# A change to a kernel

A Trainium2 kernel in Tile. Each change is traced through the code before it is run; then its result is given, and at the end why.

## The inputs

From the reference program:

~~~python
D_MODEL = 1024
BATCH = 1
SEQ = 1024
DEPTH = 1
N_MEM = 256
RWKV_HEAD = 64
RWKV_WIDTH = D_MODEL
RWKV_HEADS = RWKV_WIDTH // RWKV_HEAD
DECAY_LORA = 64
AAA_LORA = 64
VRES_LORA = 32
RWKV_GN_EPS = 64e-5
CONV_WIDTH = D_MODEL
CONV_KERNEL = 31
LN_EPS = 1e-5
MEM_HEADS = 4
MEM_WIDTH = D_MODEL
MEM_HEAD_DIM = MEM_WIDTH // MEM_HEADS
N_BRANCH = 3
RMS_EPS = 1e-6
SHIFT_SIZES = (RWKV_WIDTH, RWKV_WIDTH, RWKV_WIDTH, DECAY_LORA, AAA_LORA)
REST_SIZES = (RWKV_WIDTH, 2 * CONV_WIDTH, CONV_WIDTH, MEM_WIDTH, MEM_WIDTH, N_BRANCH * D_MODEL)
RWKV_SHIFT = sum(SHIFT_SIZES)
N_IN = RWKV_SHIFT + sum(REST_SIZES)
_first_inputs = first_inputs
_narrow_inputs = first_inputs
DEPTH_2 = 2
GLA_HEADS = 4
GLA_DK = 32
GLA_DV = 64
GLA_RANK = 16
GLA_GATE_TEMP = 16.0
DIFF_HEADS = 4
DIFF_HD = 64
DIFF_DV = 2 * DIFF_HD
HGRN_HEADS = 4
HGRN_DK = 64
HGRN_DV = 64
CHUNK = 16
Q_BLOCK = 128
ROPE_THETA = 10000.0
EPS = 1e-6
F_FLOOR = 1e-30
GLA_W = GLA_HEADS * GLA_DV
IN_W = sum(IN_SIZES)
def setup_inputs(seed=0):
    out = dict(first_inputs(seed))
    for name, value in second_inputs(seed + 1).items():
        if name != "x":
            out[name + "_2"] = value
    return out
def setup_inputs(seed=0):
    import zlib
    import numpy as np
    out = dict(_drawn_inputs(seed))
    spreads = {}
    factors = {'norm_pre_2': 2.986,
     'norm_post_2': 6.221,
     'gla_wa2_fwd_2': 7.369,
     'gla_ba_fwd_2': 8.0,
     'gla_wa2_bwd_2': 7.09,
     'gla_ba_bwd_2': 8.0,
     'gla_norm_2': 8.0,
     'diff_lq1_2': 8.0,
     'diff_lk1_2': 8.0,
     'diff_lq2_2': 6.663,
     'diff_lk2_2': 8.0,
     'diff_norm_2': 8.0,
     'hgrn_lb_logits_2': 7.618,
     'hgrn_norm_2': 8.0}
    for name, (base, spread) in spreads.items():
        noise = np.random.default_rng([zlib.crc32(name.encode()), seed]).standard_normal(out[name].shape)
        drawn = base * np.exp(spread * noise) if base else spread * noise
        out[name] = __import__('jax').numpy.asarray(drawn.astype(out[name].dtype))
    for name, factor in factors.items():
        out[name] = (out[name] * factor).astype(out[name].dtype)
    return out
~~~

## The kernel

This version passes the check below. Parts that the changes do not touch are left out, as marked.

~~~python
import math
from collections import deque
from contextlib import ExitStack, nullcontext
import numpy as np
import concourse.bass as bass
import concourse.tile as tile
from concourse import mybir
F32 = mybir.dt.float32
R32 = mybir.dt.float32r
BF16 = mybir.dt.bfloat16
U8 = mybir.dt.uint8
AF = mybir.ActivationFunctionType
ALU = mybir.AluOpType
AX = mybir.AxisListType
PSUM = bass.MemoryType.PSUM
DRAM = bass.MemoryType.DRAM
# ... lines 17 to 26 stand in the diff
PREP_AT = (9, 11, 13, 15, 17, 19)
KAP = math.exp(-0.5)
_VECS = [("g_norm", 8), ("mu_shift", 25), ("w0", 8), ("a0", 8), ("k_k", 8), ("k_a", 8), ("r_k", 8),
         ("gn_g", 8), ("gn_b", 8), ("b_glu", 16), ("b_dw", 8), ("ln_g", 8), ("ln_b", 8),
         ("b_proj_conv", 8), ("g_mem_norm", 8), ("g_final", 8), ("norm_pre_2", 16), ("norm_post_2", 16)]
VOFF, _o = {}, 0
for _n, _w in _VECS:
    VOFF[_n] = _o
    _o += _w
for _n, _w in [("w_dw", 248), ("gla_ba_f", 2), ("gla_ba_b", 2), ("gla_norm", 2), ("diff_norm", 2),
               ("hgrn_norm", 2), ("lb", 4), ("lq", 2), ("lk", 2)]:
# ... lines 38 to 63 left out
_MASKS = np.ascontiguousarray(np.concatenate([_C.pop(f"blk{h}") for h in (1, 2, 4, 8, 16, 32)], axis=1).astype(np.float32))
# ... lines 65 to 69 left out
def _rope():
# ... lines 71 to 74 left out
    fr = p % 16 + 16 * (p // 32)
    sg = np.where(p % 32 < 16, -1.0, 1.0)
    return np.ascontiguousarray(np.stack([np.cos(ang)[fr], sg[:, None] * np.sin(ang)[fr]], 1).astype(np.float32))
def pack(inp):
    f = np.ascontiguousarray
    A = {}
    A["consts"] = f(np.concatenate([a for a in _C.values()], axis=1).astype(np.float32))
# ... lines 82 to 94 left out
    for n, w in _VECS:
        cols.append(inp[n].reshape(w, 128).T)
    cols.append(inp["w_dw"][0].reshape(31, 8, 128).transpose(2, 1, 0).reshape(128, 248))
    gh = (np.array([0, 2, 1, 3])[:, None] * 32 + np.arange(32)[None, :]).reshape(-1)
    cols.append(inp["gla_ba_fwd_2"][:, gh].T)
    cols.append(inp["gla_ba_bwd_2"][:, gh].T)
    cols.append(np.concatenate([inp["gla_norm_2"]] * 2, axis=1).T)
    cols.append(inp["diff_norm_2"].T)
    cols.append(np.concatenate([inp["hgrn_norm_2"]] * 2, axis=1).T)
    cols.append(inp["hgrn_lb_logits_2"].reshape(4, 128).T)
    cols.append(np.concatenate([inp["diff_lq1_2"], inp["diff_lq2_2"]], axis=1).T)
    cols.append(np.concatenate([inp["diff_lk1_2"], inp["diff_lk2_2"]], axis=1).T)
    A["vecs"] = f(np.concatenate(cols, axis=1))
# ... lines 108 to 124 left out
GQ, GK, GV, GG, DQ, DK, DV, DG, HQ, HZF, HZB, HI, HG = 0, 1, 2, 4, 6, 10, 14, 18, 22, 24, 26, 28, 30
class Stream:
    def __init__(self, tc, items):
        self.tc, self.q, self.g = tc, deque(items), None
    def burst(self, n=1):
        while n and (self.g or self.q):
            if self.g is None:
                self.g = self.q.popleft()()
            if self.g is None or next(self.g, True):
                self.g = None
            else:
                n -= 1
    def feed(self, n, late=0):
        with self.tc.high_priority(offset=-late):
            while n > 0 and (self.g or self.q):
                if self.g is None:
                    self.g = self.q.popleft()()
                for _ in self.g or ():
                    pass
                self.g = None
                n -= 1
    def reach(self, left):
        while len(self.q) > left or (len(self.q) == left and self.g):
            self.burst()
class Kern:
    def __init__(self, tc, A, out):
        self.tc, self.nc, self.A, self.out = tc, tc.nc, A, out
        self.pinned, self.one_table, self.wlo_g, self.step = False, None, False, 4
        self.D = {}
# ... lines 154 to 161 left out
    def act(self, out, in_, func=AF.Copy, **kw):
        with self.tc.issue_after(self.one_table) if self.one_table and func in (AF.Ln, AF.Exp) else nullcontext():
            self.nc.scalar.activation(out=out, in_=in_, func=func, **kw)
    def tt(self, out, a, b, op, eng=None):
        (eng or self.nc.vector).tensor_tensor(out=out, in0=a, in1=b, op=op)
    def mul(self, out, a, b, eng=None):
        self.tt(out, a, b, ALU.mult, eng)
    def stt(self, out, a, s, b, op0, op1):
        self.nc.vector.scalar_tensor_tensor(out=out, in0=a, scalar=s, in1=b, op0=op0, op1=op1)
    def ts(self, out, a, s1, s2, op0=ALU.mult, op1=ALU.add, eng=None):
        (eng or self.nc.vector).tensor_scalar(out=out, in0=a, scalar1=s1, scalar2=s2, op0=op0, op1=op1)
    def lo(self, out, src, hi, eng=None):
        self.tt(out, src, hi.bitcast(F32), ALU.subtract, eng)
    def put(self, o, sl, src, eng=None):
        self.act(o[0][:, sl], src)
        self.lo(o[1][:, sl], src, o[0][:, sl], eng)
    def wtile(self, src, ks=range(8), keep=None):
        wp, r = self.wp, []
        for k in range(0, 8, 4):
# ... lines 181 to 183 left out
            raw = wp.tile([128, 4, 128], F32, tag="wraw", name="wraw", bufs=2)
            self.nc.sync.dma_start(out=raw, in_=src[:, k:k + 4])
            hi, lo = (wp.tile([128, 4, 128], R32, tag=t, name=t) if keep is None else keep(f"{t}{k}") for t in ("whi", "wlo"))
            self.act(hi, raw)
            self.lo(lo, raw, hi, self.nc.gpsimd if k and self.wlo_g else None)
            r += [(hi[:, i], lo[:, i]) for i in range(4)]
        return r
    def mm3(self, ps, w, act, sl, ks=range(8), ends=None):
        first, last = (0, 7) if ends is None else ends
        for k in ks:
            (hi, lo), (ah, al) = w[k], act[k]
            for i, (l, r) in enumerate(((hi, ah), (hi, al), (lo, ah))):
                self.mm(ps, l, r[:, sl], k == first and i == 0, k == last and i == 2)
    def pin(self, ins):
        if self.pinned:
            self.tc.keep_in_program_order(ins)
    def mm(self, out, lhsT, rhs, start=True, stop=True):
        self.pin(self.nc.tensor.matmul(out, lhsT=lhsT, rhs=rhs, start=start, stop=stop))
    def tr(self, out, in_):
        self.pin(self.nc.tensor.transpose(out, in_, self.C("ident")))
    def mm2(self, out, lhsT, rhs, start=True, stop=True):
        for h in HEADS:
            self.mm(out[h], lhsT[h], rhs[h], start, stop)
    def build(self, upto=("rwkv", "comb", "layer0", "out0", "layer1", "out1")):
        nc, tc = self.nc, self.tc
        with ExitStack() as es:
            self.cp = es.enter_context(self.tpool(name="cp", bufs=1))
            self.wp = es.enter_context(self.tpool(name="wp", bufs=3))
            self.dr = es.enter_context(self.tpool(name="dr", bufs=1, space=DRAM))
            self.const = self.cp.tile([128, NCONST], F32, name="const")
# ... lines 214 to 221 stand in the diff
            self.oka = self.derived("k_a", 0, 8, -1.0, 1.0)
            self.hbg = self.derived("b_glu", 8, 8, 0.5, 0.0)
            self.hln = self.derived("ln_g", 0, 16, 0.5, 0.0)
            with self.tpool(name="hp", bufs=1) as hp:
                self.hT = [(hp.tile([128, 1024], R32, name=f"hh{k}"), hp.tile([128, 1024], R32, name=f"hl{k}"))
                           for k in range(8)]
                if "rwkv" in upto:
                    self.rwkv()
                if "comb" in upto:
                    self.combine()
# ... lines 232 to 236 left out
    def start(self, main):
        nc = self.nc
        with (self.tpool(name="nx", bufs=1) as p, self.tpool(name="nxp", bufs=1, space=PSUM) as pp,
              self.tpool(name="nxm", bufs=1, side="right") as pr, self.tpool(name="nxq", bufs=2, space=PSUM) as pm):
# ... lines 241 to 244 left out
            for k in range(8):
                x = p.tile([128, 1024], F32, name=f"x{k}")
                nc.sync.dma_start(out=x, in_=self.A["xT"][:, k])
                xs.append(x)
                sq = p.tile([128, 1024], F32, tag="sq", bufs=2, name="sq")
                self.act(sq, x, AF.Square)
                for h, sl in self.halves():
                    self.mm(ss[h], self.C("ones"), sq[:, sl], k == 0, k == 7)
            rs = p.tile([128, 1024], F32, name="rs")
            for h, sl in self.halves():
# ... lines 255 to 257 left out
            for h, sl in self.halves():
                for k in range(8):
                    t = xs[k][:, sl]
                    self.stt(t, t, self.V("g_norm", k), rs[:, sl], ALU.mult, ALU.mult)
                    self.put(self.hT[k], sl, t, nc.vector if h else nc.gpsimd)
            kv = Stream(self.tc, [lambda j=j: self.mem_kv(j, mT, pm) for j in range(16)])
            kv.feed(KV)
            n = 0
            while kv.q:
                main.feed(1)
                kv.feed(2)
                n += 1
            main.feed(LEAD - n)
# ... lines 271 to 274 left out
    def eps(self, i):
        o, _ = COFF["eps"]
        return self.const[:, o + i:o + i + 1]
    def spill(self, name):
        if name not in self.D:
            self.D[name] = self.dr.tile([128, 1024], F32, name=name)
        return self.D[name]
    def project(self, wsrc, evac, dst=None, halves=(0, 1)):
        w = self.wtile(wsrc)
        for h in halves:
            sl = slice(h * 512, h * 512 + 512)
            ps = self.fl.tile([128, 512], F32, tag="fl", name="ps")
            for k in range(0, 8, self.step):
                self.mm3(ps, w, self.hT, sl, range(k, k + self.step))
                if k + self.step < 8:
# ... lines 290 to 294 left out
    def staged(self):
        return self.stg.tile([128, 512], F32, tag="st", name="st")
    def p_shift(self, j, dst=None, out=None):
        mu, om = self.V("mu_shift", j), self.omu[:, j:j + 1]
        last = self.stg.tile([128, 1], F32, tag="last", name="last", bufs=2)
        def evac(h, sl, ps):
            t = self.staged() if out is None else out[:, sl]
# ... lines 302 to 309 left out
    def p_silu(self, w, dst):
        def evac(h, sl, ps):
            t = self.staged()
# ... lines 313 to 316 left out
    def p_silu_le(self, w, dst, halves=(0, 1)):
# ... lines 318 to 345 left out
    def p_glu(self, i, dst):
        ts = []
        def gate(h, sl, ps):
# ... lines 349 to 358 left out
    def rwkv(self):
        nc, tc = self.nc, self.tc
        with ExitStack() as es, ExitStack() as es1:
# ... lines 362 to 365 left out
            p1 = self.r1 = es1.enter_context(self.tpool(name="r1", bufs=1, side="right"))
            p2, p3, p4 = self.r2, self.r3, self.r4 = pool("r2", 2), pool("r3", 3), pool("r4", 4)
# ... lines 368 to 380 left out
            left = bursts - taken
            for u, U in enumerate(units):
# ... lines 383 to 387 left out
                for s in range(STEPS):
# ... lines 389 to 400 left out
                    done = left * (u * STEPS + s) // (16 * STEPS)
# ... lines 402 to 459 left out
    def taps(self, i, h):
        nc, p1 = self.nc, self.r1
# ... lines 462 to 495 left out
        for n, _ in enumerate(self.unit_gram(units[0])):
# ... lines 497 to 499 left out
        for _ in prep:
            yield
        yield from self.unit_prep_end(units[1])
    def unit_prep(self, U):
        nc = self.nc
        pr, sl = U["pr"], U["sl"]
        p1, p2, p4, mmp, tp = self.r1, self.r2, self.r4, self.mmp, self.tp
# ... lines 507 to 517 left out
        zps = mmp.tile([128, 512], F32, tag="mm", name="zps")
# ... lines 519 to 523 left out
        aps = mmp.tile([128, 512], F32, tag="mm", name="aps")
# ... lines 525 to 542 left out
        self.act(ei, d, AF.Exp, scale=KAP)
# ... lines 544 to 548 left out
        self.act(sq, k, AF.Square, scale=self.V("k_k", pr))
        nps = mmp.tile([128, 512], F32, tag="mm", name="nps")
# ... lines 551 to 554 left out
        self.act(ri, ri, AF.Ln, scale=2.0 ** 16)
        self.act(ri, ri, AF.Exp, scale=-0.5, bias=self.eps(3))
# ... lines 557 to 560 left out
    def unit_prep_end(self, U):
# ... lines 562 to 564 left out
        for q in range(2):
            qs = slice(4 * q, 4 * q + 4)
            AR = self.r4.tile([128, 4, 128], F32, tag="AR", name="AR")
# ... lines 568 to 574 left out
        self.act(kp, av, AF.Identity, scale=self.V("k_a", pr), bias=self.oka[:, pr:pr + 1])
# ... lines 576 to 580 left out
        bps = self.mmp.tile([128, 512], F32, tag="mm", name="bps")
# ... lines 582 to 587 left out
    def unit_gram(self, U):
        nc = self.nc
        p1, p2, p4, tp = self.r1, self.r2, self.r4, self.tp
# ... lines 591 to 594 left out
        psum = lambda: tp.tile([128, 512], F32, tag="t", name="tps")
# ... lines 596 to 608 left out
        def grams(q, i):
            AR, n = U["AR"][q], 4 * q + i
            if i == 0:
# ... lines 612 to 615 left out
                MMs.append(p4.tile([128, 4, 2, 64], F32, tag="M", name="MM"))
            BK, MM = BKs[q], MMs[q]
# ... lines 618 to 623 left out
        def turned(q):
            bk = p4.tile([128, 2, 4, 64], F32, tag="bT", name="bk")
            tps = psum()
            for x in range(2):
                for i in range(2):
                    c0 = x * 256 + i * 128
                    self.tr(tps[:, c0:c0 + 128], BKs[q][:, x, 2 * i:2 * i + 2].rearrange("p n c -> p (n c)"))
            t5 = tps.rearrange("p (x n h c) -> p x n h c", x=2, n=2, h=2)
            for i, rows in enumerate(HEADS):
                for e, h in enumerate(HEADS):
                    self.act(bk[h, :, i::2], t5[rows, :, :, e])
            bks.append(bk)
        def values(q):
# ... lines 637 to 643 left out
            X, gKV = q4("X", p4), q4("gKV", p4)
# ... lines 645 to 710 left out
    def unit_chain(self, U, S):
        p2, p3 = self.r2, self.r3
        gN = U["gN"]
        yps = U["y"] = self.yp.tile([128, 512], F32, tag="y", name="yps")
        if S is not None:
            S1 = p3.tile([128, 64], F32, tag="S", name="S1")
            self.act(S1, S, scale=U["ecm"][:, 0:1])
            S = S1
        for n in range(8):
            q, i = divmod(n, 4)
            AR, X, gKV = U["AR"][q][:, i], U["X"][q][:, i], U["KV"][q][:, i]
# ... lines 722 to 740 left out
            Sn = p3.tile([128, 64], F32, tag="S", name="S")
            self.stt(Sn, c1[:, 128:192], gN[:, n:n + 1], gKV if first else gS, ALU.mult, ALU.add)
            self.mm2(ysl, SA, U["M"][q][:, i], first, True)
            S = U["S"] = Sn
# ... lines 745 to 749 left out
        pr, sl, bv, ys = U["pr"], U["sl"], U["bv"], U["ys"]
# ... lines 751 to 753 left out
        vps = self.mmp.tile([128, 512], F32, tag="mm", name="vps2")
        self.mm(vps, self.C("bones"), sq)
        yield
        self.act(sq, vps, AF.Ln, scale=1.0 / 64, bias=self.eps(1))
        self.act(sq, sq, AF.Exp, scale=-0.5)
        self.mul(ys, ys, sq)
        self.act(ys, ys, AF.Identity, scale=self.V("gn_g", pr), bias=self.V("gn_b", pr))
# ... lines 761 to 768 left out
    def halves(self):
        return [(h, slice(h * 512, h * 512 + 512)) for h in range(2)]
    def split_in(self, src, o, sl):
        r = self.staged()
        self.nc.sync.dma_start(out=r, in_=src[:, sl])
        self.put(o, sl, r)
# ... lines 775 to 783 left out
        for h, sl in self.halves():
# ... lines 785 to 789 left out
            ps = self.fl.tile([128, 512], F32, tag="fl", name="ps")
# ... lines 791 to 808 left out
        for _ in self.branch_tile(*args):
# ... lines 810 to 846 left out
        self.act(rs, rs, AF.Exp, scale=-0.5)
# ... lines 848 to 852 left out
    def mem_kv(self, i, mT, pp):
        j, v = divmod(i, 2)
        hd, e = divmod(j, 2)
        for n, shape in (f"mk{j}", [128, 256]), (f"mv{hd}", [128, 2, 256]):
            if n not in self.D:
                self.D[n] = self.dr.tile(shape, F32, name=n)
# ... lines 859 to 876 left out
    def mem(self, pool, O, burst, start):
        nc = self.nc
        p1, p2 = pool("m1", 1), pool("m2", 2)
        mmp, scp, ptp = pool("mmm", 2, space=PSUM), pool("msc", 2, space=PSUM), pool("mpt", 2, space=PSUM)
        def head(hd):
            kT, vm = [], p2.tile([128, 2, 2, 256], R32, tag="vm", name="vm")
            for e in range(2):
                r = self.staged()[:, 0:256]
                nc.sync.dma_start(out=r, in_=self.D[f"mk{2 * hd + e}"])
                kh, kl = (p1.tile([128, 256], R32, tag=t_, name=t_) for t_ in (f"kh{e}", f"kl{e}"))
# ... lines 887 to 904 left out
        def scores(q, kT, ts_):
# ... lines 906 to 914 left out
            P = p2.tile([128, 256], F32, tag="P", name="P")
# ... lines 916 to 935 left out
                ap = mmp.tile([128, 512], F32, tag="mm", name="ap")
# ... lines 937 to 945 left out
        self.pinned = True
        for i in range(32 + 3):
            if i < 32:
                hd, h, tt = i // 8, i // 4 % 2, i % 4
# ... lines 950 to 967 left out
        self.pinned = False
    def conv_ln(self, cl, sp):
        nc = self.nc
        hg, hb = self.hln[:, 0:8], self.hln[:, 8:16]
        f32 = lambda tag, **kw: cl.tile([128, 512], F32, tag=tag, name=tag, **kw)
        for h, sl in self.halves():
# ... lines 974 to 1007 left out
    def boundary(self, p2, sp, wout, Y, T, l, wk=None):
# ... lines 1009 to 1011 left out
        nxt = {None: 0, 0: 1, 1: None}[l]
        order = range(8) if l is None else LAST
        kept = {}
        for t0, t1 in ((0, 512), (512, 1024)) if l != 1 else CUT:
            sl = slice(t0, t1)
            tile_ = lambda tag, **kw: p2.tile([128, 512], F32, tag=tag, name=tag, **kw)[:, 0:t1 - t0]
            acc = [tile_(f"acc{i}", bufs=1) for i in range(2 if l is None else 1)]
            for j in range(8):
                w = kept.get(j) or self.wtile(wout[j], keep=None if wk is None or j < (2 if l else 2) else
                                              lambda t: wk.tile([128, 4, 128], R32, name=f"{t}{j}"))
                if wk is not None and j >= (2 if l else 2):
                    kept[j] = w
                ps = self.fl.tile([128, 512], F32, tag="fl", name="ps")[:, 0:t1 - t0]
                n = 0
                for k in order:
                    (hi, lo), (yh, yl) = w[k], Y[k]
                    for a, b in ((hi, yh), (hi, yl), (lo, yh)):
                        self.mm(ps, a, b[:, sl], n == 0, n == 23)
                        n += 1
                t = T[j][:, sl]
                if l is None:
                    x = tile_("raw")
                    nc.sync.dma_start(out=x, in_=self.A["xT"][:, j, sl])
                    self.tt(t, x, ps, ALU.add)
                else:
                    self.act(t, ps)
                for i in range(2 if l is None else 1):
                    sq = acc[i] if j == 0 else tile_("sq")
                    self.act(sq, t, AF.Square, scale=1.0 if i == 0 else self.V(g, g0 + j))
                    if j:
                        self.tt(acc[i], acc[i], sq, ALU.add, eng=nc.gpsimd)
            def rstd(a, name, scale=None):
                st = sp.tile([128, 512], F32, tag="st", name="st")[:, 0:t1 - t0]
                self.mm(st, self.C("ones"), a)
                r = tile_(name, bufs=1)
                src = st
                if scale is not None:
                    self.mul(r, st, scale)
                    self.mul(r, r, scale)
# ... lines 1051 to 1055 left out
            if l is None:
                r2 = rstd(acc[1], "r2", r1)
                for j in range(8):
                    t = T[j][:, sl]
                    self.stt(t, t, self.V(g, g0 + j), r1, ALU.mult, ALU.mult)
                    nc.sync.dma_start(out=self.d_x[j, :, sl], in_=t)
            else:
                a = tile_("acc1", bufs=1) if l == 0 else None
                for j in range(8):
                    t = T[j][:, sl]
                    x = tile_("raw")
                    nc.sync.dma_start(out=x, in_=self.d_x[j, :, sl])
                    self.stt(t, t, self.V(g, g0 + j), r1, ALU.mult, ALU.mult)
                    self.tt(t, t, x, ALU.add)
                    nc.sync.dma_start(out=self.d_x[j, :, sl] if l == 0 else self.out[j, :, sl], in_=t)
                    if l == 0:
                        sq = a if j == 0 else tile_("sq")
                        self.act(sq, t, AF.Square)
                        if j:
                            self.tt(a, a, sq, ALU.add, eng=nc.gpsimd)
                if l == 0:
                    r2 = rstd(a, "r2")
            if nxt is not None:
                for j in range(8):
                    t = T[j][:, sl]
                    self.stt(t, t, self.V("norm_pre_2", 8 * nxt + j), r2, ALU.mult, ALU.mult)
                    self.put(self.hT[j], sl, t)
    def layer_out(self, l):
        with ExitStack() as es:
            pool = lambda n, b, **kw: es.enter_context(self.tpool(name=n, bufs=b, **kw))
            self.logexp()
            p1, p2 = pool("e1", 1), pool("e2", 2)
            self.fl, sp = pool("efl", 2, space=PSUM), pool("est", 2, space=PSUM)
            T = [p1.tile([128, 1024], F32, name=f"t{j}") for j in range(8)]
            self.boundary(p2, sp, self.A["w_out_2"][l], self.hT, T, l, pool("ew", 1))
    def layer_stream(self, l):
        W = self.A["w_in_2"][l]
        P = lambda j, n, **kw: lambda **hs: self.p_func(W[j], self.spill(f"{n}_{l}"), **kw, **hs)
        S = lambda j, n: lambda **hs: self.p_silu_le(W[j], self.spill(f"{n}_{l}"), **hs)
        yield P(GQ, "s0q", scale=32.0 ** -0.5)
        yield P(GK, "s0k")
        yield lambda **hs: self.p_ga(l, **hs)
        for i, gates in enumerate((((GG, "g0"), (GG + 1, "g1")), ((HG, "g6"), (HG + 1, "g7")))):
            for n, j in (("z0", HZF), ("z1", HZB), ("q", HQ)):
                yield P(j + i, f"s{i + 1}{n}")
# ... lines 1101 to 1111 stand in the diff
        return t
    def layer(self, l):
        self.l = l
        with ExitStack() as es:
            self.logexp()
            stream = Stream(self.tc, self.layer_stream(l))
            with self.tpool(name="lfl", bufs=2, space=PSUM) as self.fl:
                first = [stream.q.popleft() for _ in range(FIRST)]
                for h in range(2):
                    for f in first:
                        for _ in f(halves=(h,)):
# ... lines 1123 to 1129 stand in the diff
        r = p.tile([128, 512], F32, tag="fr", name="fr", bufs=2)
        self.act(r, o, AF.Square)
        st = psum.tile([128, 512], F32, tag=tag, name="fst")
        self.mm(st, ones, r)
        self.act(r, st, AF.Ln, scale=inv, bias=self.eps(0))
        self.act(r, r, AF.Exp, scale=-0.5)
# ... lines 1136 to 1156 stand in the diff
                        self.act(Kd[c][me, sl], x[me])
                        self.act(Kd[c][ot, sl], x[me])
                        self.lo(kl[me, sl], x[me], Kd[c][me, sl])
                    else:
# ... lines 1161 to 1170 stand in the diff
            self.act(vt[:, 4 * h:4 * h + 4], tp.rearrange("p (n c) -> p n c", n=4))
        return vt
    def rope(self, pool, tags):
        r = [pool.tile([128, 1024], F32, tag=t, name="rope") for t in tags]
# ... lines 1175 to 1187 stand in the diff
                self.mul(lt[hs, e:e + 1], self.V("lq", l)[hs], self.V("lk", l)[hs])
            lps = opp.tile([128, 512], F32, tag="op", name="lps")
            self.mm(lps[:, 0:2], self.C("ones"), lt[:, 0:2])
            self.act(lt[:, 2:4], lps[:, 0:2], AF.Exp)
            self.tt(lt[:, 4:5], lt[:, 3:4], lt[:, 2:3], ALU.subtract)
            self.ts(lt[:, 5:6], lt[:, 4:5], 1.0, -li)
            nw = p1.tile([128, 1], F32, name="nw")
            self.ts(nw, self.V("diff_norm", l), 1.0 - li, 0.0)
            Qz = [[p1.tile([128, 128], R32, name=f"qz{s}{c}") for c in range(2)] for s in range(2)]
            for s in range(2):
# ... lines 1198 to 1200 left out
            def weights(Qs, Kd, kl, t0, D):
                P = []
                ts_, slot = slice(t0, t0 + 128), next(turn) % 2
                for c in range(2):
                    nc.gpsimd.tensor_copy(out=Qz[slot][c][HEADS[c]], in_=Qs[c][HEADS[c], ts_])
                for c in range(2):
                    sc = scp.tile([128, 1024], F32, tag="sc", name="sc")
                    for q, k, first in ((Qs[c][:, ts_], Kd[c], True), (Qz[slot][c], kl, False)):
                        for kb in range(2):
                            ks = slice(kb * 512, kb * 512 + 512)
                            self.mm(sc[:, ks], q, k[:, ks], first, not first)
                    nc.vector.reduce_max(out=D[:, c:c + 1], in_=sc, axis=AX.X, negate=True)
                    p = p3.tile([128, 1024], F32, tag="p", name="p")
                    self.act(p, sc, AF.Exp, bias=D[:, c:c + 1], accum_out=D[:, 2 + c:3 + c])
                    P.append(p)
                nc.vector.reciprocal(out=D[:, 4:6], in_=D[:, 2:4])
# ... lines 1217 to 1262 stand in the diff
        raw = self.wp.tile([128, 4, 128], F32, tag="wraw", name="wraw", bufs=2).rearrange("p a b -> p (a b)")
        self.nc.sync.dma_start(out=raw[:, 0:256], in_=self.A["w_ga"][l].rearrange("p k c -> p (k c)"))
        self.nc.sync.dma_start(out=raw[0:32, 256:512], in_=self.A["w_a2"][l])
        r3 = raw[:, 0:256].rearrange("p (k c) -> p k c", k=8)
        self.act(wh, r3)
        self.lo(wl, r3, wh)
        wa2 = self.staged()
        self.act(wa2[0:32, 0:256], raw[0:32, 256:512])
        dst = [self.spill(f"s0z{d}_{l}") for d in range(2)]
        for h in halves:
            sl = slice(h * 512, h * 512 + 512)
            ps = self.fl.tile([128, 512], F32, tag="fl", name="ps")
            w = [(wh[:, k], wl[:, k]) for k in range(8)]
            self.mm3(ps[0:32], w, self.hT, sl, range(4))
            yield
            self.mm3(ps[0:32], w, self.hT, sl, range(4, 8))
            ga = self.staged()
            self.act(ga[0:32], ps[0:32])
            for d in range(2):
                zp = self.fl.tile([128, 512], F32, tag="fl", name="zp")
                self.mm(zp, wa2[0:32, 128 * d:128 * d + 128], ga[0:32])
                x = self.staged()
# ... lines 1285 to 1287 left out
    def scans(self, l, stream):
        nc, tc = self.nc, self.tc
        with ExitStack() as es:
            pool = lambda n, b, **kw: es.enter_context(self.tpool(name="s" + n, bufs=b, **kw))
            p1, p2 = self.s1, self.s2 = pool("1", 1), pool("2", 2)
            self.s3 = pool("3", 3)
            self.fl, self.qt, self.qa, self.qo = (pool("fl", 2, space=PSUM), pool("t", 2, space=PSUM),
                                                 pool("a", 2, space=PSUM), pool("o", 2, space=PSUM))
            self.msk = p1.tile([128, 384], U8, name="msk")
            m = self.staged()[:, 0:384]
            nc.sync.dma_start(out=m, in_=self.A["masks"])
            nc.vector.tensor_copy(out=self.msk, in_=m)
            lb = self.lower_bounds(p1) if l else None
            count = iter(range(1000))
            def burst():
                if next(count) % SKIP:
                    stream.burst()
            self.rot = None
            left = len(stream.q)
            self.value_rows(stream, l)
            nxt = self.scan_prep(0, l, lb)
            stream.feed(PV)
            self.pinned = True
            for i in range(3):
                cur = nxt
# ... lines 1313 to 1327 stand in the diff
        for k in range(8):
            raw = self.wp.tile([128, 4, 128], F32, tag="wraw", name="wraw", bufs=2).rearrange("p a b -> p (a b)")
            nc.sync.dma_start(out=raw, in_=self.A["w_v2"][l, :, k])
            if k % 2 == 0:
                hi, lo = ((self.held(k, R32), self.held(k + 1, R32)) if k < 4 else
                          (self.s2.tile([128, 1024], R32, tag=t, name="vw") for t in ("u", "KT")))
            o = slice(512 * (k % 2), 512 * (k % 2) + 512)
            self.act(hi[:, o], raw)
            self.lo(lo[:, o], raw, hi[:, o])
            w.append((hi[:, o], lo[:, o]))
        rows = [self.dr.tile([128, 512], F32, name=f"sv{n}_{l}") for n in range(8)]
        self.D[f"sv_{l}"] = rows
        def tile(n):
            ts_ = slice(n * 128, n * 128 + 128)
            ps = self.fl.tile([128, 512], F32, tag="fl", name="ps")
            for k in range(8):
                (hi, lo), (ah, al) = w[k], self.hT[k]
                for i, (a, b) in enumerate(((ah, hi), (al, hi), (ah, lo))):
                    self.mm(ps, a[:, ts_], b, k == 0 and i == 0, k == 7 and i == 2)
                if k == 3:
                    yield
            t = self.staged()
            self.act(t, ps)
            nc.sync.dma_start(out=rows[n], in_=t)
            yield
        stream.q.extendleft([lambda n=n: tile(n) for n in reversed(range(8))])
# ... lines 1354 to 1356 left out
        self.act(e, e, AF.Exp, scale=-1.0)
        self.act(e, e, AF.Ln, bias=self.C("ones")[:, 0:1])
        return e
    def scan_prep(self, i, l, lb):
# ... lines 1361 to 1363 left out
        def ld(n, j):
            t = self.held(j)
            nc.sync.dma_start(out=t, in_=self.D[f"s{i}{n}_{l}"])
            return t
        I = dict(i=i, G=G, cells=[(slice(64 * e + g * dk, 64 * e + g * dk + dk), e, g) for g in range(G) for e in range(2)])
# ... lines 1369 to 1388 left out
    def lower_bounds(self, p1):
        o = VOFF["lb"]
        l0, l1 = self.vecs[:, o:o + 2], self.vecs[:, o + 2:o + 4]
        t = p1.tile([128, 8], F32, name="lbt")
        r = p1.tile([128, 4], F32, name="lb")
        m, e0, e1, s = (t[:, 2 * i:2 * i + 2] for i in range(4))
        self.tt(m, l0, l1, ALU.max)
        self.tt(e0, l0, m, ALU.subtract)
        self.tt(e1, l1, m, ALU.subtract)
        self.act(t[:, 2:6], t[:, 2:6], AF.Exp)
        self.tt(s, e0, e1, ALU.add)
        self.nc.vector.reciprocal(out=s, in_=s)
        self.mul(e0, e0, s)
        self.mul(e1, e1, s)
        self.tt(r[:, 0:2], e0, e1, ALU.add)
        self.tt(r[:, 0:2], r[:, 0:2], e0, ALU.subtract)
# ... lines 1405 to 1410 left out
    def scan_levels(self, I, burst):
        nc = self.nc
        p1, p2 = self.s1, self.s2
        G, cells, q, (kf, kb), (gf, gb) = I["G"], I["cells"], I["q"], I["k"], I["g"]
        T = lambda tag, pool: pool.tile([128, 1024], F32, tag=tag, name=tag)
        AT = [T(f"AT{g}", p1) for g in range(G)]
# ... lines 1417 to 1435 left out
        for li, hh in enumerate((1, 2, 4, 8, 16, 32)):
# ... lines 1437 to 1439 left out
            for d in range(2):
                t2 = tots[d].rearrange("p (b x) -> p b x", x=2)
                t = p1.tile([128, 512 if li % 2 == 0 else 256], F32, tag=f"tot{d}{li % 2}", name="tot")[:, 0:nb]
                self.mul(t, t2[:, :, 0], t2[:, :, 1])
                nt.append(t)
# ... lines 1445 to 1447 left out
            if hh == 1:
                self.mul(vw(QQ)[:, :, 0], vw(gb)[:, :, 0], vw(q)[:, :, 0])
                self.mul(vw(QQ)[:, :, 1], vw(gf)[:, :, 1], vw(q)[:, :, 1])
# ... lines 1451 to 1455 left out
            for arr, x, t in ((kf, 0, of[:, :, 1:2]), (kb, 1, ob[:, :, 0:1]), (gf, 1, of[:, :, 0:1]), (gb, 0, ob[:, :, 1:2])):
                self.mul(vw(arr)[:, :, x], vw(arr)[:, :, x], t.to_broadcast([128, nb, hh]))
            if hh == 1:
                self.mul(gf, gf, q)
                self.mul(gb, gb, q)
            tots = nt
        I.update(AT=AT, tots=tots)
    def scan_out(self, I, l, nw, burst):
        nc = self.nc
        p1, p2 = self.s1, self.s2
        G, cells, AT, Q = I["G"], I["cells"], I["AT"], I["g"]
        Vst = [p1.tile([128, 8, 128], F32, tag=f"Vst{g}", name="Vst") for g in range(G)]
        for g in range(G):
            c0 = 128 * (I["i"] + 1 if I["i"] else g)
            for n in range(8):
                nc.sync.dma_start(out=Vst[g][:, n], in_=self.D[f"sv_{l}"][n][:, c0:c0 + 128])
        sb = []
        for d in range(2):
            k = I["k"][d]
            ust = p2.tile([128, 64, 16], F32, tag="u", name="ust")
            KT = []
            for hb in range(2):
                kt = p2.tile([128, 4, 128], F32, tag="KT", name="KT")
                tp = self.qt.tile([128, 512], F32, tag="t", name="tp")
                for i in range(4):
                    n = 4 * hb + i
                    self.tr(tp[:, i * 128:i * 128 + 128], k[:, n * 128:n * 128 + 128])
                self.act(kt, tp.rearrange("p (n c) -> p n c", n=4))
                burst()
                KT.append(kt)
            up = [self.qt.tile([128, 512], F32, tag="t", name="up") for _ in range(2)]
            for g in range(G):
                for j, n, x, e in self.quads():
                    r, h = cells[2 * g + e][0], HEADS[x]
                    o = 64 * (7 - j if d else j)
                    self.mm(up[x][r, o:o + 64], KT[j // 4][h, j % 4, r], Vst[g][h, j, HEADS[e]])
            for x in range(2):
                self.act(ust[:, :, x ^ d::2], up[x].rearrange("p (n v) -> p v n", v=64))
                burst()
            df = p1.tile([128, 64, 16], F32, tag="e", name="df")
            dec = I["tots"][d].rearrange("p (o n) -> p o n", o=1)
            self.act(df, (dec if d == 0 else dec[:, :, ::-1]).to_broadcast([128, 64, 16]))
            nc.vector.memset(df[:, :, 0:1], 0.0)
            fl = lambda t: t.rearrange("p v n -> p (v n)")
            nc.vector.tensor_tensor_scan(out=fl(ust), data0=fl(df), data1=fl(ust), initial=0.0, op0=ALU.mult, op1=ALU.add)
            S = self.s3.tile([128, 16, 64], F32, tag="kk", name="S")
            self.act(S, ust.rearrange("p v n -> p n v"))
            sb.append(S)
        y0 = I["i"] + 5 if I["i"] else 0
        last = lambda: None
        for g in range(G):
            for hb in range(2):
                ops = [self.qo.tile([128, 512], F32, tag="o", name="ops") for _ in range(2)]
                part = lambda b, e, n: ops[b][HEADS[e], n % 8 * 64:n % 8 * 64 + 64]
                new = [True, True]
                for d, n0 in ((0, -1), (1, 14)):
                    for j, n, x, e in self.quads(4 * hb, 4 * hb + 4):
                        r, sn = cells[2 * g + e][0], n0 - n if d else n + n0
                        if 0 <= sn < 15:
                            self.mm(part(e, e, n), sb[d][r, sn], Q[d][r, n * 64:n * 64 + 64], new[e], False)
                            new[e] = False
                for j, n, x, e in self.quads(4 * hb, 4 * hb + 4):
                    h, c = HEADS[x], 512 * e + 64 * j
                    self.mm(part(x, e, n), Vst[g][h, j, HEADS[e]], AT[g][h, c:c + 64], x != e and j % 4 == 0, j % 4 == 3)
                o = p2.tile([128, 512], F32, tag="os", name="os")
                two = lambda t, e, x: t[HEADS[e]].rearrange("p (j x c) -> p j x c", x=2, c=64)[:, :, x]
                for e in range(2):
                    self.act(o[HEADS[e]], ops[e][HEADS[e]])
                    self.tt(two(o, e, 1 - e), two(o, e, 1 - e), two(ops[1 - e], e, 1 - e), ALU.add)
                burst()
                last()
# ... lines 1527 to 1533 stand in the diff
    return t.rearrange("p (n c) -> p n c", c=64)
def kernel(**inputs):
    import concourse.bacc as _bacc
    from concourse.bass_utils import run_bass_kernel_spmd as _run
    nc = _bacc.Bacc("TRN2", target_bir_lowering=False, num_devices=1)
    packed = pack({n: np.asarray(a) for n, a in inputs.items()})
    arrays, aps = {}, {}
    for name, a in packed.items():
        arrays[f"in_{name}_dram"] = a
        aps[name] = nc.dram_tensor(f"in_{name}_dram", a.shape, mybir.dt.from_np(a.dtype), kind="ExternalInput").ap()
# ... lines 1544 to 1549 left out
~~~

## The check

Each version is built for the chip and then run in the instruction-level simulator with its race detector on. The run must end, and the outputs must be finite and agree with the reference within bounds. A version can fail by a data race, a semaphore race, a deadlock, NaN or inf, wrong values, a read of memory that it has not written, or a refusal by the build. The simulator fills memory that was never written with NaN and refuses most reads of bytes that still belong to an earlier tile. Tile gives a tile its slot at its first write; tiles of one tag take their slots in the order in which the code first writes them, while other ready work may be reordered; a deadlock over slots is found when the kernel is built.

## Change 1, to the kernel above

~~~diff
--- before.py
+++ after.py
@@ -17,10 +17,11 @@
 PREP = 200
 KV, MB = 4, 2
 STEPS, LEAD, LEAD_IN = 24, 9, 72
-FIRST, SKIP, PV = 6, 14, 5
+FIRST, SKIP, PV = 6, 4, 5
 RL, CUT = 2, ((0, 512), (512, 768), (768, 1024))
 GT = 16
-NEED = 10
+NEED = dict(scan=18, qk=14, v=13, scans=8, heads=(5, 2), gate=1)
+LOOK = 2
 LAST = (0, 1, 6, 7, 2, 3, 4, 5)
 HEADS = (slice(0, 64), slice(64, 128))
 GRAM = (1, 0, 0, 1, 1, 1, 1, 1, 1, 1, 1, 1, 1, 1, 1, 1, 1, 0, 1, 0, 1, 0, 1, 0)
@@ -214,8 +215,9 @@
             nc.sync.dma_start(out=self.const, in_=self.A["consts"])
             self.vecs = self.cp.tile([128, NVEC], F32, name="vecs")
             nc.sync.dma_start(out=self.vecs, in_=self.A["vecs"])
-            for n in ("d_rwkv", "d_x", "d_y"):
+            for n in ("d_rwkv", "d_x"):
                 setattr(self, n, self.dr.tile([8, 128, 1024], F32, name=n))
+            self.d_y = [self.dr.tile([8, 128, 1024], F32, name=f"d_y{i}") for i in range(2)]
             self.stg = es.enter_context(self.tpool(name="st", bufs=3))
             self.omu = self.derived("mu_shift", 0, 25, -1.0, 1.0)
             self.hw0 = self.derived("w0", 0, 16, 0.5, 0.0)
@@ -1101,11 +1103,11 @@
             for j, n in gates:
                 yield S(j, n)
         for hd in range(4):
-            yield S(DG + hd, f"g{2 + hd}")
-        for hd in range(4):
             for n, j, sc in (("q", DQ, 0.125), ("k", DK, 1.0)):
                 yield lambda j=j + hd, n=f"d{hd}{n}_{l}", sc=sc: self.p_rope(W[j], self.spill(n), sc)
             yield P(DV + hd, f"d{hd}v")
+            for j in {1: (0, 1), 3: (2, 3)}.get(hd, ()):
+                yield S(DG + j, f"g{2 + j}")
     def load(self, pool, name, sl=slice(0, 1024), tag=None):
         t = pool.tile([128, sl.stop - sl.start], F32, tag=tag or name, name="ld")
         self.nc.sync.dma_start(out=t, in_=self.D[name][:, sl])
@@ -1123,7 +1125,7 @@
                             pass
             self.hq = es.enter_context(self.tpool(name="hq", bufs=2))
             self.scans(l, stream)
-            self.diff(l)
+            self.diff(l, stream)
     def held(self, i, dt=F32):
         return self.hq.tile([128, 1024], dt, tag=f"h{i}", name=f"h{i}")
     def finish_head(self, p, psum, tag, o, ones, inv, nw, gate, sl):
@@ -1136,21 +1138,27 @@
         self.stt(o, o, nw, r, ALU.mult, ALU.mult)
         g = self.load(p, gate, sl, "fg")
         self.mul(o, o, g)
+    def keep_out(self, p, o, j, sl):
+        hi, lo = p.tile([128, 512], F32, tag="fr", name="yhi", bufs=2).bitcast(R32), o.bitcast(R32)
+        self.act(hi, o)
+        self.lo(lo, o, hi)
+        for d, t in zip(self.d_y, (hi, lo)):
+            self.nc.sync.dma_start(out=d[j, :, sl], in_=t.bitcast(F32))
     def logexp(self):
         if self.one_table:
             return
         ld = self.tc.keep_in_program_order(self.nc.scalar.preload_act_table_set("natural_log_exp_and_others"))
         self.one_table = ld.ins
-    def diff_load(self, n, l, sl):
-        t = self.staged()
+    def diff_load(self, n, l, sl, pool):
+        t = pool.tile([128, 512], F32, tag="dl", name="dl") if pool else self.staged()
         self.nc.sync.dma_start(out=t, in_=self.D[f"d{n}_{l}"][:, sl])
         return t
-    def diff_qk(self, hd, l):
+    def diff_qk(self, hd, l, pool):
         nc = self.nc
         Qs, Kd, kl = [self.held(c, R32) for c in range(2)], [self.held(2 + c, R32) for c in range(2)], self.held(4, R32)
         for isk, n in ((1, "k"), (0, "q")):
             for h, sl in self.halves():
-                x = self.diff_load(f"{hd}{n}", l, sl)
+                x = self.diff_load(f"{hd}{n}", l, sl, pool)
                 for c in range(2):
                     me, ot = HEADS[c], HEADS[1 - c]
                     if isk:
@@ -1161,10 +1169,10 @@
                         self.act(Qs[c][me, sl], x[me])
                         self.lo(Qs[c][ot, sl], x[me], Qs[c][me, sl])
         return Qs, Kd, kl
-    def diff_v(self, hd, l, psum, tag):
+    def diff_v(self, hd, l, pool, psum, tag):
         vt = self.held(5).rearrange("p (n c) -> p n c", n=8)
         for h, sl in self.halves():
-            x = self.diff_load(f"{hd}v", l, sl)
+            x = self.diff_load(f"{hd}v", l, sl, pool)
             tp = psum.tile([128, 512], F32, tag=tag, name="tp")
             for i in range(4):
                 self.tr(tp[:, i * 128:i * 128 + 128], x[:, i * 128:i * 128 + 128])
@@ -1175,13 +1183,16 @@
         for i in range(2):
             self.nc.sync.dma_start(out=r[i], in_=self.A["rope"][:, i])
         return r
-    def diff(self, l):
+    def diff(self, l, stream):
         nc, tc = self.nc, self.tc
         li = 0.8 - 0.6 * math.exp(-0.3 * l)
         with ExitStack() as es:
             pool = lambda n, b, **kw: es.enter_context(self.tpool(name=n, bufs=b, **kw))
-            p1, p2, p3 = pool("d1", 1), pool("d2", 2), pool("d3", 5)
-            opp, wtp, scp = pool("dop", 1, space=PSUM), pool("dwt", 3, space=PSUM), pool("dsc", 2, space=PSUM)
+            p1, p2, p3 = pool("d1", 1), pool("d2", 2), pool("d3", 2 * LOOK + 2)
+            opp, wtp, scp = pool("dop", 1, space=PSUM), pool("dwt", 2, space=PSUM), pool("dsc", 2, space=PSUM)
+            self.fl = pool("dfl", 1, space=PSUM)
+            self.rot = self.rope(p1, ("rot0", "rot1"))
+            self.step, self.pinned = 2, True
             lt = p1.tile([128, 8], F32, name="lt")
             nc.vector.memset(lt, 0.0)
             for e, hs in enumerate(HEADS):
@@ -1217,46 +1228,94 @@
                 self.stt(D[:, 5:6], D[:, 5:6], lt[:, 5:6], D[:, 2:3], ALU.mult, ALU.mult)
                 self.stt(P[1], P[1], D[:, 5:6], P[0], ALU.mult, ALU.add)
                 return P[1]
-            def attend(hd, ops, half):
-                (Qs, Kd, kl), vt = ops
-                sl = slice(half * 512, half * 512 + 512)
-                o_ps = opp.tile([128, 4, 128], F32, tag="op", name="o_ps")
-                D = p2.tile([128, 4, 8], F32, tag="D", name="D")
-                for tt in range(4):
-                    p = weights(Qs, Kd, kl, half * 512 + tt * 128, D[:, tt])
-                    wT = p2.tile([128, 8, 128], F32, tag="wT", name="wT")
-                    for hb in range(2):
-                        wt = wtp.tile([128, 512], F32, tag="wt", name="wt")
-                        for i in range(4):
-                            kt = 4 * hb + i
-                            self.tr(wt[:, i * 128:i * 128 + 128], p[:, kt * 128:kt * 128 + 128])
-                        self.act(wT[:, 4 * hb:4 * hb + 4], wt.rearrange("p (n c) -> p n c", n=4))
-                    for kt in range(8):
-                        self.mm(o_ps[:, tt], wT[:, kt], vt[:, kt], kt == 0, kt == 7)
+            def turned(p):
+                wT = p2.tile([128, 8, 128], F32, tag="wT", name="wT")
+                for hb in range(2):
+                    wt = wtp.tile([128, 512], F32, tag="wt", name="wt")
+                    for i in range(4):
+                        kt = 4 * hb + i
+                        self.tr(wt[:, i * 128:i * 128 + 128], p[:, kt * 128:kt * 128 + 128])
+                    self.act(wT[:, 4 * hb:4 * hb + 4], wt.rearrange("p (n c) -> p n c", n=4))
+                return wT
+            four = lambda a: a.rearrange("p (n o) -> p n o", o=1).to_broadcast([128, 4, 128])
+            def normed(o_ps, D):
                 o = p2.tile([128, 4, 128], F32, tag="os", name="os")
+                q = p1.tile([128, 4, 128], F32, tag="oq", name="oq")
                 r = p2.tile([128, 8], F32, tag="or", name="or")
-                for tt in range(4):
-                    self.act(o[:, tt], o_ps[:, tt], AF.Square, scale=D[:, tt, 4:5], accum_out=r[:, tt:tt + 1])
+                self.mul(o, o_ps, four(D[:, :, 4]))
+                self.act(q, o, AF.Square)
+                nc.vector.reduce_sum(out=r[:, 0:4], in_=q, axis=AX.X)
                 self.act(r[:, 4:8], r[:, 0:4], AF.Ln, scale=1.0 / 128, bias=self.eps(0))
                 self.act(r[:, 4:8], r[:, 4:8], AF.Exp, scale=-0.5)
-                self.mul(r[:, 4:8], r[:, 4:8], D[:, :, 4])
-                self.mul(o, o_ps, r[:, 4:8].rearrange("p (n o) -> p n o", o=1).to_broadcast([128, 4, 128]))
+                self.mul(o, o, four(r[:, 4:8]), eng=nc.gpsimd)
+                return o
+            waits = []
+            def out(o, hd, sl):
                 tp = wtp.tile([128, 512], F32, tag="wt", name="otp")
                 for tt in range(4):
                     self.tr(tp[:, tt * 128:tt * 128 + 128], o[:, tt])
                 g = self.load(p2, f"g{2 + hd}_{l}", sl, "fg")
                 self.stt(g, tp, nw, g, ALU.mult, ALU.mult)
-                self.put(self.hT[2 + hd], sl, g)
-            nxt = self.head0
-            for hd in range(4):
-                cur = nxt
-                attend(hd, cur, 0)
-                for _, sl in self.halves():
-                    self.split_in(self.d_y[LAST[hd]], self.hT[LAST[hd]], sl)
-                if hd < 3:
+                if stream.q or stream.g:
+                    self.keep_out(p1, g, 2 + hd, sl)
+                    waits.append((2 + hd, sl))
+                else:
+                    self.put(self.hT[2 + hd], sl, g)
+            def kept():
+                for j, sl in [(j, sl) for j in LAST[:4] for _, sl in self.halves()] + waits:
+                    for d, t in zip(self.d_y, self.hT[j]):
+                        nc.sync.dma_start(out=t[:, sl].bitcast(F32), in_=d[j, :, sl])
+            cur = {0: self.head0}
+            Ds, P = {}, {}
+            def ahead(b):
+                hd, half, tt = b // 8, b // 4 % 2, b % 4
+                if tt == 0:
+                    Ds[b // 4] = p3.tile([128, 4, 8], F32, tag="D", name="D")
+                (Qs, Kd, kl), _ = cur[hd]
+                P[b] = weights(Qs, Kd, kl, half * 512 + tt * 128, Ds[b // 4][:, tt])
+            done, total = 0, 8 * NEED["scans"]
+            def share(n):
+                nonlocal done
+                while done < n and (stream.q or stream.g):
+                    stream.burst()
+                    done += 1
+            for b in range(LOOK):
+                ahead(b)
+                share(2 * b + 2)
+            pending = None
+            o_ps, held_back = None, True
+            for b in range(32):
+                hd, half, tt = b // 8, b // 4 % 2, b % 4
+                if b + LOOK < 32:
+                    ahead(b + LOOK)
+                goal = 4 + (b + 1) * 44 / 18 if b < 18 else 48 + 2 * (b - 17)
+                share((done + goal) / 2)
+                wT = turned(P.pop(b))
+                if pending and tt == 1:
+                    out(*pending)
+                    pending = None
+                share(goal)
+                if tt == 0:
+                    o_ps = opp.tile([128, 4, 128], F32, tag="op", name="o_ps")
+                vt = cur[hd][1]
+                for kt in range(8):
+                    self.mm(o_ps[:, tt], wT[:, kt], vt[:, kt], kt == 0, kt == 7)
+                if tt == 3:
+                    pending = normed(o_ps, Ds[b // 4]), hd, slice(half * 512, half * 512 + 512)
+                if hd < 3 and b % 8 == 1:
+                    if hd:
+                        stream.reach(NEED["heads"][hd - 1])
+                        done = max(done, total - 8 * len(stream.q))
                     with tc.high_priority(offset=-PREP):
-                        nxt = self.diff_qk(hd + 1, l), self.diff_v(hd + 1, l, wtp, "wt")
-                attend(hd, cur, 1)
+                        nxt = self.diff_qk(hd + 1, l, p2)
+                elif hd < 3 and b % 8 == 2:
+                    with tc.high_priority(offset=-PREP):
+                        cur[hd + 1] = nxt, self.diff_v(hd + 1, l, p2, wtp, "wt")
+                if held_back and not (stream.q or stream.g):
+                    kept()
+                    held_back = False
+            out(*pending)
+            self.step, self.pinned = 4, False
     def p_ga(self, l, halves=(0, 1)):
         wh, wl = (self.wp.tile([128, 4, 128], R32, tag=t, name=t).rearrange("p a b -> p (a b)")[:, 0:256].rearrange(
             "p (k c) -> p k c", k=8) for t in ("whi", "wlo"))
@@ -1313,15 +1372,18 @@
                 self.scan_levels(cur, burst)
                 if i == 0:
                     stream.reach(left)
+                elif i == 1:
+                    stream.reach(NEED["scan"])
                 if i < 2:
                     nxt = self.scan_prep(i + 1, l, lb)
                 else:
-                    stream.reach(NEED)
-                    qk = self.diff_qk(0, l)
+                    stream.reach(NEED["qk"])
+                    qk = self.diff_qk(0, l, None)
                 self.scan_out(cur, l, self.V("hgrn_norm" if i else "gla_norm", l), burst)
+            stream.reach(NEED["v"])
+            self.head0 = qk, self.diff_v(0, l, None, self.qt, "t")
+            stream.reach(NEED["scans"])
             self.pinned = False
-            self.head0 = qk, self.diff_v(0, l, self.qt, "t")
-            stream.feed(1000)
     def value_rows(self, stream, l):
         nc = self.nc
         w = []
@@ -1527,7 +1589,7 @@
                 sl = slice(hb * 512, hb * 512 + 512)
                 def last(o=o, j=y0 + g, sl=sl):
                     self.finish_head(p1, self.qt, "t", o, self.C("bones"), 1.0 / 64, nw, f"g{j}_{l}", sl)
-                    nc.sync.dma_start(out=self.d_y[j, :, sl], in_=o)
+                    self.keep_out(p1, o, j, sl)
         burst()
         last()
 def c8(t):
~~~

### Trace

1. The diff in order.
 - Constants: SKIP 14→4, NEED becomes a dict, LOOK=2.
 - `d_y` becomes two DRAM tiles [8,128,1024].
 - `layer_stream`: gates g2..g5 move behind heads 1 and 3.
 - `layer`: `diff` receives the stream.
 - `keep_out`: new; tag "fr", DRAM `d_y0`/`d_y1`.
 - `diff_load`, `diff_qk` and `diff_v` take a pool, tag "dl".
 - `diff` pools: p3 of 6, PSUM dop 1, dwt 2, dsc 2, dfl 1; rope tiles "rot0"/"rot1"; step 2, pinned.
 - `attend` becomes a 32-trip loop with `ahead`, `share`, `turned`, `normed`, `out`, `kept`.
 - `scans`: new `reach` values, no final `feed(1000)`.
 - `last` in `scan_out` calls `keep_out`.

2. Is each spill made before its load? Stream items: 3 + 2·5 + (12+4) = 29. `FIRST` takes 6, so `left` = 23: g0, g1, s2z0, s2z1, s2q, g6, g7, then 16. After scan 1's levels `reach(18)` completes g0, g1 and the s2 trio; `scan_prep(2)` reads those. `reach(14)` completes g6, g7, d0q, d0k; `diff_qk(0)` reads the last two. `reach(13)` completes d0v. `reach(8)` completes d1q, d1k, d1v, g2, g3. Remaining: d2q, d2k, d2v, d3q, d3k, d3v, g4, g5. `heads=(5,2)`: b=9 completes the d2 trio, b=17 the d3 trio. Head 1 at b=1 needs only the d1 trio. All match.

3. Does SKIP=4 starve gate g0 in `scan_out(0)`? The burst calls before the first real `last()` are 8 in the d loop and one each for hb=0 and hb=1, so 10, of which at least 7 act. `project` at step 4 has one visible mid yield per half and apparently one after evacuation, so 4 per item, and g0's first half needs about 2. g1's first half is loaded at call 12, at least 9 acting, and needs 6. g6 is first loaded at call 10 of `scan_out(1)`, at least 7 acting, with g6 at the queue head at the latest. Enough, although lines 318 to 345 (`p_silu_le`) are left out.

4. Are g4 and g5 ready in `diff`? Step 2 gives four chunks a half, 8 bursts an item, at most 64 in all. At b=17 goal = 4+44 = 48 and `reach(2)` leaves g4, g5, `done`=48. b=20: goal 54. b=21: `share(55)` precedes `out` for head 2 half 0, so g4 has had 7 bursts and its first half took 4. b=25: 63 bursts, g4 ended at 56. b=26: 66, the stream is exhausted; g5 is first loaded at b=29. Covered.

5. Can an `out` overwrite hT while projections still read it? The test `if stream.q or stream.g` sends the result to `keep_out` and records it in `waits`. A generator parked at its last yield keeps `stream.g` set, which only delays the restore. `kept()` runs once after the stream empties and fills j=0,1,6,7 plus `waits`; later outs use `put`. With outs at b=5,9,13,17,21,25 deferred or put, and 29 and the tail put, hT[2..5] is complete in both halves. Tile tracks the DMA writes against earlier matmul reads.

6. Is the DMA into an R32 tile legal? The Trainium skill's DMA page says a float32r destination casts, and casting is for GpSimd only. Both sides here are F32, the SBUF side by `bitcast(F32)`, so it is a plain copy on sync. The bytes were written by `act` and `lo` with R32 outputs, hence already rounded. Whether the builder demands an R32-typed producer directly before a matmul is not shown; some doubt stays.

7. In-place `lo(lo, o, hi)`: output and in0 are the same elements at the same positions, one ascending stream with two sources; the skill's overlap trouble concerns shifted copies. Both DMAs read before "fr", "os" or "fg" rotate, since Tile's release waits on all accessors.

8. PSUM banks: dop 1, dwt 2, dsc [128,1024] F32 = 4 KiB = 2 banks × 2 = 4, dfl 1. Sum 8, exactly all. `lps` shares "op" and is read before o_ps(0). With dfl one slot, half 1's first matmul waits for half 0's evacuation, issued earlier by `project`; the pinned PE order does not invert that in the printed lines.

9. Slots of "p": six, two per `weights`. With block b−1's `turned` already standing before it, `ahead(b+2)` finds the tiles of at most two blocks live, so two slots are free. First trips: blocks 0, 1, then 2 fill six; block 3 at b=1 comes after `turned(P.pop(0))`. Last: block 31 at b=29 comes after the `turned` of 28. No cycle. "D" has six slots and at most three live groups.

10. Held tiles, two slots per tag: head 2's qk at b=9 replaces head 0, last scored by `ahead(7)` at b=5; its v at b=10 replaces head 0's, last used at b=7. Head 3 at b=17/18 likewise. `cur[1]` is set at b=2, first used by `ahead(8)` at b=6.

11. `normed`: `self.mul(o, o_ps, four(D[:, :, 4]))` has one PSUM input on VectorE, which the skill's PSUM page permits. The GpSimd multiply touches only SBUF. `reduce_sum` over q [128,4,128] gives [128,4]. The algebra is unchanged: scale by 1/sum, square-mean over 128, rsqrt. Four successive groups in one o_ps bank each close before the next start, so cleared bits do no harm.

12. Does a generator straddle closing pools? `reach(8)` finishes the running item at length 8. Overrun below 8 would need many bursts in `scan_levels`, whose lines are partly left out; SKIP=4 lowers the rate. `self.rot` and `self.fl` are replaced in `diff`. Whether `p_rope` takes another scan pool is left out.

13. Space: growth of p 4, rot 8, oq 2, fr 4, dl 4 KiB, about 22 KiB per partition. hT 64, held about 48, wp 16, st 6 and diff about 61 give near 195 KiB plus constants of unprinted width, below about 208. The total cannot be formed exactly.

14. Weighing: no certain fault appears. The riskiest access is the restore DMA into hT while projections read it, closed by `if held_back and not (stream.q or stream.g)` and Tile's tracking. Residual doubt lies in the R32 producer check, the space and the unprinted `p_rope`. The forecast is a pass.

Verdict before the run: it passes the check (chance of passing: 77 in 100).

### Result

The version produced NaN or inf.

~~~text
NonfiniteError: g4_0_27443 has 65536 nan elements, 100%
~~~

## Trying a fix

The message names gate g4 of layer 0; 65536 = 128 x 512, one whole half, so `out` for head 2 loads spill bytes never written. `reach` ends through `burst`, which does not count a generator's exhaustion: it pops the next item and runs it to its first yield. Thus `reach(2)` at b=17 leaves one queued item and g4 one yield in. The change's `done = max(done, total - 8 * len(stream.q))` gives 56, so no share bursts before b=22, while b=21 loads g4. Called with an item still running at length 8, `reach(8)` would likewise start d2q at step 4 in the scan pools; with step 2 afterwards its first half would omit k=6 and 7. `reach` is best stopped at the item's end; mending only `done` would leave that straddle possible.

~~~diff
--- before.py
+++ after.py
@@ -147,5 +147,8 @@
     def reach(self, left):
         while len(self.q) > left or (len(self.q) == left and self.g):
-            self.burst()
+            if self.g is None:
+                self.g = self.q.popleft()()
+            if self.g is None or next(self.g, True):
+                self.g = None
 class Kern:
     def __init__(self, tc, A, out):
~~~

After `reach(2)` two items remain and `done` is 48; b=21 gives g4 seven bursts before its load, against about four needed for half 0. `reach` itself no longer starts the next item before the scan pools close and `step` changes. No tile or byte is added. Each `reach` now advances one yield less; the left-out gate lines and the restores into hT, possibly hidden until now, hold the remaining doubt. Chance of passing: 76 in 100.

The patched version passed the check.

The pass confirms that g4 was short of bursts; "about four needed" rests on left-out lines. "Each `reach` now advances one yield less" is too wide: `reach(5)` at b=9 does nothing in either version. The patch cures the fault and gives up one early yield per overrun. At b=9 `done` still takes 40 for 29 bursts; `8 * len(stream.q)` omits the running item. Not run on a chip.

## Why change 1 failed

The deciding rule comes from the code: a load sees only writes issued before it, and `spill` creates the name without filling it. `g4_0` has no `reach` of its own before its load, only the `done` schedule. Before the change `stream.feed(1000)` finished every item inside `scans`, so an overrun cost nothing. A chip would be harmed too, multiplying by stale DRAM bytes (not run).

The trace in hindsight. Step 4 went wrong: "`reach(2)` leaves g4, g5, `done`=48". It assumed that `reach` stops exactly between items and never evaluated `total - 8 * len(stream.q)` after the call. The 7 bursts counted for g4 by b=21 were in fact 1. Its line "b=26: 66, the stream is exhausted" is false for the same reason: `done` is 66 there, but only 55 bursts are real. So is "b=25: 63 bursts", of which 52 are real. In the patched version its counts from b=17 on hold as values of `done`, except that the stream ends after 64 and `done` stops at 65 at b=26.

Step 12's "`reach(8)` finishes the running item at length 8" is off too: the bursts in the scans have already brought the queue to length 7 with d2q's first half run, so `reach(8)` does nothing.

Step 5's list is off as well. In the failing version 15 real bursts remain after b=17, so `done` reaches 71 at b=29 just before `out`, with `stream.g` still set. That output is kept and restored, not put. Its deferral logic still holds.

Step 2 is right for the six head spills, whose loads follow a direct `reach`.

To carry over. When a consumer's data is guaranteed only by a progress counter that is resynchronised from a queue length, run the stop call by hand, including the call that exhausts an item, and compare credited with real chunks before the first load.
